# A change to a kernel

A Trainium2 kernel in raw Bass. Each change is traced through the code before it is run; then its result is given, and at the end why.

## The inputs

From the reference program:

~~~python
D_MODEL = 1024
BATCH = 1
SEQ = 512
DEPTH = 2
CHUNK = 64
Q_BLOCK = 128
N_BUCKETS = 32
MAX_DISTANCE = 128
EPS = 1e-6
A_HEADS = D_MODEL // 256
A_QK_DIM = 64
A_V_DIM = 2 * A_QK_DIM
A_WIDTH = A_HEADS * A_V_DIM
CONV_CH = D_MODEL // 2
CONV_WIDTH = 31
EVEN_IN = 3 * A_WIDTH + 2 * CONV_CH
GLA_HEADS = 4
GLA_KEY = D_MODEL // 2
GLA_VAL = D_MODEL
GLA_DK = GLA_KEY // GLA_HEADS
GLA_DV = GLA_VAL // GLA_HEADS
GATE_RANK = 16
GATE_TAU = 16.0
ODD_IN = 2 * GLA_KEY + 2 * GLA_VAL + GATE_RANK
PEER_HEADS = 8
N_KEYS = 128
N_EXPERTS = N_KEYS * N_KEYS
PEER_TOPK = 16
PEER_KEY_DIM = 256
PEER_HALF = PEER_KEY_DIM // 2
TOKEN_BLOCK = 128
kernel_name = "hybrid_diffattn_conformer_gla_peer"
_drawn_inputs = setup_inputs
def setup_inputs(seed: int = 0) -> dict:
    key = jax.random.key(seed)
    ks = iter(jax.random.split(key, 32))
    f32 = jnp.float32
    n_even = (DEPTH + 1) // 2
    n_odd = DEPTH // 2
    def nrm(shape, scale):
        return jax.random.normal(next(ks), shape, f32) * scale
    def gain(shape):
        return 1.0 + nrm(shape, 0.02)
    return {
        "x": nrm((BATCH, SEQ, D_MODEL), 1.0),
        "rel_bias": nrm((N_BUCKETS, A_HEADS), 0.1),
        "ln_mix": gain((DEPTH, D_MODEL)),
        "ln_ffn": gain((DEPTH, D_MODEL)),
        "even_w_in": nrm((n_even, D_MODEL, EVEN_IN), D_MODEL ** -0.5),
        "lam_q1": nrm((n_even, A_QK_DIM), 0.1),
        "lam_k1": nrm((n_even, A_QK_DIM), 0.1),
        "lam_q2": nrm((n_even, A_QK_DIM), 0.1),
        "lam_k2": nrm((n_even, A_QK_DIM), 0.1),
        "subln_g": gain((n_even, A_V_DIM)),
        "conv_w": nrm((n_even, CONV_WIDTH, CONV_CH), CONV_WIDTH ** -0.5),
        "conv_b": nrm((n_even, CONV_CH), 0.02),
        "conv_ln_g": gain((n_even, CONV_CH)),
        "conv_ln_b": nrm((n_even, CONV_CH), 0.02),
        "even_w_out": nrm((n_even, A_WIDTH + CONV_CH, D_MODEL), (A_WIDTH + CONV_CH) ** -0.5),
        "odd_w_in": nrm((n_odd, D_MODEL, ODD_IN), D_MODEL ** -0.5),
        "w_gate2": nrm((n_odd, GATE_RANK, GLA_KEY), GATE_RANK ** -0.5),
        "b_gate2": nrm((n_odd, GLA_KEY), 0.1),
        "gla_norm_g": gain((n_odd, GLA_DV)),
        "odd_w_out": nrm((n_odd, GLA_VAL, D_MODEL), GLA_VAL ** -0.5),
        "peer_w_query": nrm((DEPTH, D_MODEL, PEER_HEADS * PEER_KEY_DIM), D_MODEL ** -0.5),
        "peer_sub_keys": nrm((DEPTH, PEER_HEADS, 2, N_KEYS, PEER_HALF), PEER_HALF ** -0.5),
        "peer_u": nrm((DEPTH, N_EXPERTS, D_MODEL), D_MODEL ** -0.5),
        "peer_v": nrm((DEPTH, N_EXPERTS, D_MODEL), 0.25),
        "ln_final": gain((D_MODEL,)),
    }
def setup_inputs(seed=0):
    import zlib
    import numpy as np
    out = dict(_drawn_inputs(seed))
    spreads = {}
    factors = {'lam_q1': 63.302,
     'conv_ln_g': 2.825,
     'conv_ln_b': 3.035,
     'gla_norm_g': 14.551,
     'ln_final': 8.117,
     'ln_ffn': 3.034,
     'subln_g': 2.951}
    for name, (base, spread) in spreads.items():
        noise = np.random.default_rng([zlib.crc32(name.encode()), seed]).standard_normal(out[name].shape)
        drawn = base * np.exp(spread * noise) if base else spread * noise
        out[name] = __import__('jax').numpy.asarray(drawn.astype(out[name].dtype))
    for name, factor in factors.items():
        out[name] = (out[name] * factor).astype(out[name].dtype)
    return out
~~~

## The kernel

This version passes the check below. Parts that the changes do not touch are left out, as marked.

~~~python
import math
from contextlib import ExitStack
import numpy as np
import concourse.bass as bass
from concourse import mybir
F32 = mybir.dt.float32
BF16 = mybir.dt.bfloat16
U32 = mybir.dt.uint32
ALU = mybir.AluOpType
ACT = mybir.ActivationFunctionType
AX = mybir.AxisListType.X
P = 128
D = 1024
T = 512
KD = D // P
TT = T // P
# ... lines 17 to 19 left out
QK = 64
# ... lines 21 to 24 left out
CHUNK = 64
# ... lines 26 to 28 left out
TAU = 16.0
PH = 8
TOPK = 16
NK = 128
REL = 640
TPG = 4
NG = NK // TPG
STREAM = 2 * NK
RING = 8
CHK = 32
GT = 1
TD = T - GT * P
DT = TT - GT
NCK = TD // CHK
# ... lines 43 to 51 stand in the diff
C_CONVW = C_SUBG + 1
C_CONVB = C_CONVW + CT * TAPS
C_LNG = C_CONVB + CT
C_LNB = C_LNG + CT
C_GLAG = C_LNB + CT
C_LAM = C_GLAG + 2
NCOL = C_LAM + 4
K_ID = 0
# ... lines 60 to 67 left out
A_XS = 16384
A_PICK = 20480
A_X = A_PICK + 3 * TT * P
A_GR = A_X + 4096 + 3072 + 256
A_SMALL = A_GR + 2 * TPG * TD
A_RING = A_SMALL + 2176
# ... lines 74 to 80 stand in the diff
    skew_d = nc.dram_tensor("skew_scratch", [HEADS, P, REL], F32).ap()
    with ExitStack() as ctx:
        def sb(name, shape, dt=F32):
            return ctx.enter_context(nc.sbuf_tensor(name, shape, dt))
        def sem(name):
            return ctx.enter_context(nc.semaphore(name))
        x = sb("x_res", [P, TT, D])
        xnT = sb("xnT", [P, KD, T])
        xnh = sb("xnh", [P, KD, TD], BF16)
        xnl = sb("xnl", [P, KD, TD], BF16)
# ... lines 91 to 113 left out
        ps = ctx.enter_context(nc.psum_tensor("ps", [P, 8, 512], F32))
        def view(at, *shape):
            n = int(np.prod(shape))
            v = arena[:, at:at + n]
            if len(shape) == 1:
                return v
            names = "abcd"[:len(shape)]
            return v.rearrange(f"p ({' '.join(names)}) -> p {' '.join(names)}", **dict(zip(names[1:], shape[1:])))
        def viewb(at, *shape):
            n = int(np.prod(shape)) // 2
            v = arena[:, at:at + n].bitcast(BF16)
            names = "abcd"[:len(shape)]
            return v.rearrange(f"p ({' '.join(names)}) -> p {' '.join(names)}", **dict(zip(names[1:], shape[1:])))
        ident = const[:, K_ID:K_ID + P]
# ... lines 128 to 132 left out
        hi = viewb(A_HI, RING, D)
        lo = viewb(A_LO, RING, D)
        xs = view(A_XS, TT, D)
        xg = xs[:, 0]
        hst = [view(A_XS + D + TPG * TD * s, TPG, TD) for s in range(2)]
        hsf = [view(A_XS + D + TPG * TD * s, TPG * TD) for s in range(2)]
        picks = view(A_PICK, 3, TT, P)
        pk = viewb(A_GR + TPG * TD, 4, TD)
# ... lines 141 to 173 left out
        qk_w = view(A_X, KD * 2 * P + 2 * NK)
# ... lines 175 to 178 left out
        sc = view(o + 1024, TT, 2, NK)
        sc2 = view(o + 2048, TT, 2, NK)
# ... lines 181 to 192 left out
        ex = view(o + 512, TT * PH, TOPK)
        esm = view(o + 1024, TT * PH)
        erc = view(o + 1056, TT * PH)
        gt = view(o + 1088, TT, P)
        pos = [view(o + 1600 + 64 * s, TT * TOPK) for s in range(3)]
        eidx = view(o + 1792, P).bitcast(U32)
        hg = view(o + 1920, P)
        cf = view(o + 2048, P)
        assert o + 2176 <= A_RING
# ... lines 202 to 209 stand in the diff
        f_g = view(0, D)
        f_y = view(4096, TT, D)
        consts_in = sem("consts_in")
        x_in = [sem(f"x_in{tt}") for tt in range(TT)]
        lnf_in = sem("lnf_in")
# ... lines 215 to 267 left out
        tile_used = sem("tile_used")
        gelu_done = sem("gelu_done")
        h_out = [sem(f"h_out{s}") for s in range(2)]
# ... lines 271 to 275 left out
        topk_done = sem("topk_done")
        ge_sub = sem("ge_sub")
        ge_exp = sem("ge_exp")
        ge_ready = sem("ge_ready")
        pick_tr = sem("pick_tr")
        pick_i = sem("pick_i")
        oh_ready = sem("oh_ready")
        g_built = sem("g_built")
        g_read = sem("g_read")
        g_out = [sem(f"g_out{s}") for s in range(2)]
        gh_in = [sem(f"gh_in{s}") for s in range(2)]
        cf_ready = sem("cf_ready")
        chi_ready = sem("chi_ready")
        clo_ready = sem("clo_ready")
# ... lines 290 to 305 left out
        def _(sp):
# ... lines 307 to 320 left out
            def peer_loads(L):
                T0, G0 = STREAM * L, 2 * NG * L
# ... lines 323 to 326 left out
                def head_load(h):
                    sp.wait_ge(s_done, h + (PH * L + 1))
                    sp.dma_start(qk_w, wq_d[L, h]).then_inc(wq_in, 16)
                def stream_load(src, g, s):
                    sp.wait_ge(hi_ready, T0 + TPG * (g - 1))
                    sp.wait_ge(lo_ready, T0 + TPG * (g - 1))
                    sp.dma_start(rawf[s], src).then_inc(raw_in[s], 16)
                with sp.Fori(0, PH) as h:
                    head_load(h)
                    for s in range(2):
                        stream_load(u_d[L, h * 2 + (2 + s)], h * 2 + (2 + s), s)
                with sp.Fori(PH, 2 * PH - 1) as h:
# ... lines 339 to 361 stand in the diff
            sp.dma_start(skew_d.rearrange("h p r -> p h r"), m_tab).then_inc(tab_out, 16)
            sp.wait_ge(tab_out, 16)
            skewed = bass.AP(skew_d.tensor, P - 1, [[REL - 1, P], [P * REL, HEADS], [1, T]])
            sp.dma_start(m_bias, skewed).then_inc(bias_in, 16)
            for b in range(2, NB0):
# ... lines 367 to 372 left out
            sp.wait_ge(tile_used, STREAM + RING)
# ... lines 374 to 386 left out
        def _(pool):
            pool.memset(m_up[:, :, 0:TAPS - 1], 0.0).then_inc(pool_prep, 1)
            def gather(L, g):
# ... lines 390 to 392 left out
                if g < P and g % TOPK == 0:
                    pool.wait_ge(eidx_ready, PH * L + g // TOPK + 1)
                at = bass.IndirectOffsetOnAxis(ap=eidx[:, g % P:g % P + 1], axis=0)
                pool.indirect_dma_start(ring[n % NBUF], None, ur_d[L] if g < P else vr_d[L], at).then_inc(gat_in[n % NBUF], 16)
            for g in range(2 * P):
                gather(0, g)
            pool.wait_ge(tile_used, STREAM + RING)
# ... lines 400 to 404 left out
        def _(act):
            act.sem_inc(g_read, 2)
            act.sem_inc(gelu_done, 2)
            for s in range(2):
                act.dma_start(prime[s:s + 1], const_d[s:s + 1, 0:P]).then_inc(h_out[s], 16)
                act.dma_start(prime[2 + s:3 + s], const_d[s:s + 1, 0:P]).then_inc(g_out[s], 16)
            for s in range(2):
                act.wait_ge(h_out[s], 16)
                act.wait_ge(g_out[s], 16)
            def norm(k):
# ... lines 415 to 421 left out
                act.activation(std[:], ss[:], ACT.Sqrt, bias=epsc[:], scale=1.0 / D).then_inc(norm_std, 1)
            def norm_out(k):
                for kd in range(KD):
                    act.wait_ge(xt_done, KD * k + kd + 1)
                    act.activation(xnT[:, kd], ps[:, kd % 2], ACT.Copy,
                                   scale=cols[:, C_GAIN + KD * k + kd:C_GAIN + KD * k + kd + 1]).then_inc(xt_out, 1)
            unit = [0]
            def unit_out(dst, func=ACT.Copy, scale=1.0, rows=P):
# ... lines 430 to 432 left out
                act.activation(dst, ps[0:rows, j % 2], func, scale=scale).then_inc(p_free, 1)
            def mixer0():
# ... lines 435 to 437 left out
                act.activation(lame[:], ps[:, 7, 0:2], ACT.Exp).then_inc(setup_ev, 1)
# ... lines 439 to 454 left out
                def evac(u):
# ... lines 456 to 459 left out
                    act.activation(m_pT[:, u % 2, 0:n], ps[:, 6, 0:n], ACT.Copy).then_inc(pt_out, 1)
# ... lines 461 to 463 left out
                    act.activation(m_ao[:, u // HEADS, (u % HEADS) * DV:(u % HEADS + 1) * DV],
                                   ps[:, 7, (u % 2) * DV:(u % 2 + 1) * DV], ACT.Copy)
# ... lines 466 to 470 left out
                for u in range(16):
# ... lines 472 to 476 left out
                    if u == 8:
                        act.wait_ge(st_done, 2)
                        act.activation(m_std, ps[:, 1], ACT.Sqrt, bias=epsc[:], scale=1.0 / (CT * P)).then_inc(cstd_ready, 1)
                    if u == 11:
                        for ct in range(CT):
                            act.wait_ge(cn_ready, ct + 1)
                            act.activation(m_cat[:, CT + ct], m_y[:, ct], ACT.Silu, bias=cols[:, C_LNB + ct:C_LNB + ct + 1],
                                           scale=cols[:, C_LNG + ct:C_LNG + ct + 1]).then_inc(conv_out, 1)
                act.drain()
                act.activation(hstd[:], hss[:], ACT.Sqrt, bias=epsc[:], scale=1.0 / DV).then_inc(hstd_ready, 1)
            def mixer1():
# ... lines 488 to 490 left out
                for tt in range(TT):
# ... lines 492 to 494 left out
                    act.activation(g_rl[:, tt], ps[:, j % 2], ACT.Relu, scale=-1.0)
                    act.activation(g_ab[:, tt], ps[:, j % 2], ACT.Abs).then_inc(p_free, 1)
                act.drain()
                act.activation(g_ab, g_ab, ACT.Exp, scale=-1.0)
                act.drain()
                act.activation(g_ab, g_ab, ACT.Ln, bias=1.0).then_inc(lg_abs, 1)
                for h in range(HEADS):
                    unit_out(g_qT[:, h], scale=float(P) ** -0.5)
                for tt in range(TT):
                    unit_out(g_dec[:, tt], ACT.Exp, scale=-1.0 / TAU)
# ... lines 505 to 507 left out
                act.activation(dcy[:].rearrange("p h c -> p (h c)"), ps[:, j % 2, 0:HEADS * NCH], ACT.Exp,
                               scale=-1.0 / TAU).then_inc(p_free, 1)
# ... lines 510 to 523 left out
                act.activation(hstd[:], hss[:], ACT.Sqrt, bias=epsc[:], scale=1.0 / DVG).then_inc(hstd_ready, 1)
            def split_hi(n, s, first):
                if first is not None:
                    act.wait_ge(raw_in[s // TPG], first)
                act.wait_ge(tile_used, n + 1)
                act.activation(hi[:, s], raw[s // TPG][:, s % TPG], ACT.Copy).then_inc(hi_ready, 1)
            def peer(L):
                T0, G0 = STREAM * L, 2 * NG * L
                norm(2 * L + 1)
                norm_out(2 * L + 1)
                def ahead(n):
                    split_hi(T0 + n, n % RING, 8 * G0 + 16 * (n // RING + 1) if n % TPG == 0 else None)
                for n in range(TPG):
                    ahead(n)
                def tile(n, between=None):
# ... lines 539 to 545 stand in the diff
                    act.activation(hst[c % 2][:, n % TPG], ps[:, n % 2, 0:TD], ACT.Gelu_apprx_tanh).then_inc(gelu_done, 1)
                def h_store(c):
                    act.wait_ge(gelu_done, NK * L + TPG * (c + 1) + 2)
                    act.dma_start(h_d[c], hsf[c % 2]).then_inc(h_out[c % 2], 16)
                def queries_out(h):
                    act.wait_ge(q_done, h + (PH * L + 1))
                    act.activation(qT.rearrange("p a b -> p (a b)"), ps[:, 2:4].rearrange("p a b -> p (a b)"),
                                   ACT.Copy).then_inc(q_out, 1)
                def scores_out(h):
                    act.wait_ge(s_done, h + (PH * L + 2))
# ... lines 556 to 600 stand in the diff
            peer(0)
            mixer1()
            peer(1)
            norm(4)
        @block.vector
        def _(dve):
            dve.sem_inc(topk_done, 1)
            dve.sem_inc(clo_ready, 2)
# ... lines 609 to 612 left out
            dve.tensor_scalar(subg[:], cols[:, C_SUBG:C_SUBG + 1], 1.0 - LAM_INIT, None, ALU.mult)
            dve.tensor_tensor(lamp[:, 0:1], cols[0:QK, C_LAM:C_LAM + 1], cols[0:QK, C_LAM + 1:C_LAM + 2], ALU.mult)
            dve.tensor_tensor(lamp[:, 1:2], cols[0:QK, C_LAM + 2:C_LAM + 3], cols[0:QK, C_LAM + 3:C_LAM + 4], ALU.mult)
            for h in range(HEADS):
                last = dve.tensor_scalar(m_rbb[0:32, h], ones[0:32], relb[:, h:h + 1], None, ALU.mult)
            last.then_inc(prep, 1)
            def norm(k):
# ... lines 620 to 622 left out
                for tt in range(TT):
                    dve.tensor_scalar((m_xs if k == 0 else xs)[:, tt], x[:, tt], rstd[:, tt:tt + 1], None, ALU.mult).then_inc(xs_ready, 1)
# ... lines 625 to 635 left out
            def mixer0():
# ... lines 637 to 642 left out
                for pair in ((0, 1), (2, 3)):
                    for ct in pair:
                        dve.wait_ge(p_free, 4 * (ct // 2) + ct % 2 + 3)
                        u = m_up[:, ct, TAPS - 1:]
                        dve.tensor_tensor(u, u, m_sig[:, ct], ALU.mult)
                    for j in range(TAPS):
                        dve.drain()
                        for ct in pair:
                            w = cols[:, C_CONVW + ct * TAPS + j:C_CONVW + ct * TAPS + j + 1]
                            u = m_up[:, ct, j:j + T]
                            if j == 0:
                                last = dve.tensor_scalar(m_y[:, ct], u, w, cols[:, C_CONVB + ct:C_CONVB + ct + 1],
                                                         ALU.mult, ALU.add)
                            else:
                                last = dve.scalar_tensor_tensor(m_y[:, ct], u, w, m_y[:, ct], ALU.mult, ALU.add)
                last.then_inc(conv_done, 1)
                dve.wait_ge(setup_ev, 1)
                dve.scalar_tensor_tensor(nlam[:], lame[:, 1:2], -LAM_INIT, lame[:, 0:1], ALU.add, ALU.subtract)
# ... lines 661 to 663 left out
                def logits(u):
# ... lines 665 to 667 left out
                    for s in range(2):
                        dve.scalar_tensor_tensor(m_e[:, u % 2, s, 0:n], ps[:, 2 + 2 * (u % 2) + s, 0:n], QK ** -0.5,
                                                 m_bias[:, h, T - n:T], ALU.mult, ALU.add).then_inc(l_read, 1)
                    dve.drain()
                    dve.tensor_reduce(nmax[:, u, :], m_e[:, u % 2, :, 0:n], AX, ALU.max, negate=True).then_inc(nm_ready, 1)
                def combine(u):
# ... lines 674 to 680 left out
                    dve.scalar_tensor_tensor(e1, e1, einv[:, u, 0:1], e2, ALU.mult, ALU.add).then_inc(p_ready, 1)
                logits(0)
                for u in range(16):
                    if u == 0:
                        dve.wait_ge(st_done, 1)
                        for ct in range(CT):
                            dve.scalar_tensor_tensor(m_y[:, ct], ps[:, 0], -1.0 / (CT * P), m_y[:, ct],
                                                     ALU.mult, ALU.add).then_inc(yc_ready, 1)
# ... lines 689 to 697 left out
                    if u == 10:
                        for ct in range(CT):
                            dve.tensor_tensor(m_y[:, ct], m_y[:, ct], m_rs, ALU.mult).then_inc(cn_ready, 1)
# ... lines 701 to 703 left out
                for u in range(16):
                    a = m_ao[:, u // HEADS, (u % HEADS) * DV:(u % HEADS + 1) * DV]
                    dve.tensor_scalar(a, a, hrstd[:, u:u + 1], None, ALU.mult).then_inc(heads_ready, 1)
                for h in range(HEADS):
                    dve.wait_ge(tr_done, h + 1)
                    dve.tensor_scalar(m_cat[:, h], ps[:, 2 + h % 2], subg[:, 0:1], None, ALU.mult).then_inc(tr_free, 1)
                project_out(0)
            def mixer1():
# ... lines 712 to 714 left out
                for tt in range(TT):
                    dve.wait_ge(p_free, U0 + 1 + TT + HEADS + TT + 1 + tt + 1)
                    dve.tensor_tensor(g_k[:, tt], g_k[:, tt], g_dec[:, tt], ALU.mult).then_inc(kdec_ready, 1)
                for c in range(NCH):
                    for h in range(HEADS):
# ... lines 720 to 724 left out
                        else:
                            dve.wait_ge(st_ready, HEADS * (c - 1) + h + 1)
                            dve.scalar_tensor_tensor(g_st[:, c, h], g_st[:, c - 1, h], dcy[:, h, c:c + 1], kv,
                                                     ALU.mult, ALU.add).then_inc(st_ready, 1)
                for tt in range(TT):
                    dve.wait_ge(go_ss, HEADS * (tt + 1))
                    dve.wait_ge(p_free, U0 + 1 + TT + HEADS + TT + 1 + TT + 2 * TT + 2 * TT)
                    for b in range(2):
                        g = g_g[:, tt, b * 512:(b + 1) * 512]
                        dve.tensor_tensor(g, g, ps[:, 4 + 2 * (tt % 2) + b], ALU.mult).then_inc(go_out, 1)
# ... lines 735 to 737 left out
                for tt in range(TT):
                    for h in range(HEADS):
                        g = g_g[:, tt, h * DVG:(h + 1) * DVG]
                        dve.tensor_scalar(g, g, hrstd[:, tt * HEADS + h:tt * HEADS + h + 1], None,
                                          ALU.mult).then_inc(heads_ready, 1)
                for kd in range(KD):
                    dve.wait_ge(tr_done, HEADS + kd + 1)
                    dve.tensor_scalar(g_oT[:, kd], ps[:, 2 + kd % 2], cols[:, C_GLAG + kd % 2:C_GLAG + kd % 2 + 1], None,
                                      ALU.mult).then_inc(tr_free, 1)
                project_out(1)
            def split_lo(n, s, first):
# ... lines 749 to 751 left out
                dve.tensor_tensor(lo[:, s], raw[s // TPG][:, s % TPG], hi[:, s], ALU.subtract).then_inc(lo_ready, 1)
            def peer(L):
                T0, G0 = STREAM * L, 2 * NG * L
                norm(2 * L + 1)
                for kd in range(KD):
# ... lines 757 to 759 left out
                    dve.tensor_tensor(xnl[:, kd], xnT[:, kd, GT * P:T], xnh[:, kd], ALU.subtract).then_inc(xn_split, 1)
                def ahead(n):
                    split_lo(T0 + n, n % RING, 8 * G0 + 16 * (n // RING + 1) if n % TPG == 0 else None)
# ... lines 763 to 773 left out
                def dots(count):
                    for _ in range(count):
                        if taken[0] < P:
                            row, g = taken_in()
                            dve.tensor_tensor_reduce(row, row, xg, 1.0, 0.0, ALU.mult, ALU.add,
                                                     hg[:, g:g + 1]).then_inc(gat_free, 1)
                            if taken[0] == P:
                                dve.drain().then_inc(hg_ready, 1)
                def sums(count):
                    for _ in range(count):
                        if taken[0] < 2 * P:
                            row, g = taken_in()
                            dve.scalar_tensor_tensor(x[:, 0], row, cf[:, g:g + 1], x[:, 0], ALU.mult, ALU.add).then_inc(gat_free, 1)
                            dve.drain()
                for h in range(PH):
                    pairs = [(tt, s) for tt in range(TT) for s in range(2)]
                    ahead(RING * h + 4)
                    ahead(RING * h + 5)
                    if h:
                        dots(HEAD_DOTS // 2)
                    dve.wait_ge(s_out, h + (PH * L + 1))
                    ahead(RING * h + 6)
# ... lines 796 to 805 left out
                    ahead(RING * h + 7)
# ... lines 807 to 809 left out
                    for first, rows, width in ((0, 4, TOPK), (4, TOPK - 4, 4)):
                        a = val[:, :, 0, first:first + rows].unsqueeze(3).to_broadcast([P, TT, rows, width])
                        b = val[:, :, 1, 0:width].unsqueeze(2).to_broadcast([P, TT, rows, width])
                        at = 0 if first == 0 else 80
                        dve.tensor_tensor(cand[:, :, at:at + rows * width].rearrange("p t (a b) -> p t a b", a=rows),
# ... lines 815 to 818 left out
                    ahead(RING * h + 8)
# ... lines 820 to 826 left out
                    ahead(RING * h + 9)
# ... lines 828 to 830 left out
                    dve.tensor_copy(picks[:, 2, :, h * TOPK:(h + 1) * TOPK], cval)
                    dve.drain()
                    ci = cidx.rearrange("p a k -> p (a k)").bitcast(U32)
                    side, shift, low = [p.bitcast(U32) for p in pos]
                    dve.tensor_scalar(side, ci, 6, None, ALU.logical_shift_right)
                    dve.drain()
                    dve.tensor_scalar(shift, side, -2.0, 4.0, ALU.mult, ALU.add)
                    dve.tensor_scalar(low, side, -12.0, 15.0, ALU.mult, ALU.add)
                    dve.drain()
                    dve.tensor_tensor(side, ci, shift, ALU.logical_shift_right)
                    dve.tensor_tensor(rank[1].bitcast(U32), ci, low, ALU.bitwise_and)
                    ahead(RING * h + 10)
# ... lines 843 to 845 left out
                    for s in range(2):
# ... lines 847 to 852 left out
                        dve.tensor_tensor(mul.rearrange("p (a k) r -> p a k r", a=TT), e4, ix, ALU.mult)
                        if s == 0:
                            ahead(RING * h + 11)
                        dve.drain()
                        last = dve.tensor_reduce(picks[:, s, :, h * TOPK:(h + 1) * TOPK],
                                                 mul.rearrange("p (a k) r -> p a k r", a=TT), AX, ALU.add)
                    last.then_inc(topk_done, 1)
                    dve.drain()
# ... lines 861 to 872 stand in the diff
                dve.reciprocal(erc, esm)
# ... lines 874 to 884 stand in the diff
                    return v.unsqueeze(2).to_broadcast([P, BT // 2, P, 2])
                def hots(b):
                    hot = [oh[:, k, b % 2].rearrange("p (a n c) -> p a n c", n=P, c=2) for k in range(3)]
                    every = iota_2[:].unsqueeze(1).to_broadcast([P, BT // 2, P, 2])
                    dve.wait_ge(g_built, NB * L + b + 1)
                    dve.tensor_tensor(hot[1], every, along(1, b), ALU.is_equal)
                    dve.tensor_tensor(hot[0], every, along(0, b), ALU.is_equal)
# ... lines 892 to 928 stand in the diff
                    dve.wait_ge(out_done, DT * L + tt)
                    xp = x[:, tt].rearrange("p (a b) -> p a b", a=2)
                    dve.tensor_tensor(xp, xp, ps[:, 2 * tt:2 * tt + 2], ALU.add).then_inc(x_new, 1)
            mixer0()
            peer(0)
# ... lines 934 to 939 left out
            for tt in range(TT):
                dve.scalar_tensor_tensor(f_y[:, tt], x[:, tt], rstd[:, tt:tt + 1], f_g, ALU.mult,
                                         ALU.mult).then_inc(xs_ready, 1)
        @block.tensor
        def _(pe):
            pe.sem_inc(tile_used, RING)
# ... lines 946 to 949 left out
            def norm(k):
                for kd in range(KD):
                    if kd >= 2:
                        pe.wait_ge(xt_out, KD * k + kd - 1)
                    for tt in range(TT):
                        if kd == 0:
                            pe.wait_ge(xs_ready, TT * k + tt + 1)
                        last = pe.transpose(ps[:, kd % 2, tt * P:(tt + 1) * P], (m_xs if k == 0 else xs)[:, tt, kd * P:(kd + 1) * P], ident)
# ... lines 958 to 967 left out
            def by_columns(b, c, cols_of=P):
                arrived(b)
                bank = unit_bank()
                at = slice(c * P, c * P + cols_of)
                for kd in range(KD):
                    last = pe.matmul(bank[0:cols_of], wblk[b % 2][:, kd, at], xnT[:, kd], start=kd == 0, stop=kd == KD - 1)
                last.then_inc(p_done, 1)
            def by_tokens(b, tt):
                arrived(b)
                bank = unit_bank()
                at = slice(tt * P, (tt + 1) * P)
                for kd in range(KD):
                    last = pe.matmul(bank, xnT[:, kd, at], wblk[b % 2][:, kd], start=kd == 0, stop=kd == KD - 1)
                last.then_inc(p_done, 1)
            def project_out(b0, src, order):
                for dh in range(2):
                    b = b0 + dh
                    arrived(b)
                    for tt in range(TT):
# ... lines 987 to 990 left out
                        at = slice(tt * P, (tt + 1) * P)
                        for n, (kd, done, count) in enumerate(order):
                            if dh == 0 and tt == 0:
                                pe.wait_ge(done, count)
                            last = pe.matmul(ps[:, j % 2], src[:, kd, at], wblk[b % 2][:, kd], start=n == 0, stop=n == KD - 1)
                        last.then_inc(o_done, 1)
            def mixer0():
# ... lines 998 to 1013 left out
                def logits(u):
# ... lines 1015 to 1018 left out
                    for s in range(2):
                        at = slice(s * QK, (s + 1) * QK)
# ... lines 1021 to 1061 left out
            def mixer1():
# ... lines 1063 to 1090 left out
                for c in range(NCH):
                    at = slice((c % 2) * CHUNK, (c % 2 + 1) * CHUNK)
                    for hp in range(2):
# ... lines 1094 to 1096 left out
                        for h in (2 * hp, 2 * hp + 1):
                            last = pe.matmul(ps[:, 2 + n % 2, (h % 2) * DVG:(h % 2 + 1) * DVG],
                                             g_k[at, c // 2, h * P:(h + 1) * P], g_v[at, c // 2, h * DVG:(h + 1) * DVG],
                                             start=True, stop=True)
                        last.then_inc(kv_done, 1)
                for tt in range(TT):
# ... lines 1103 to 1105 left out
                    for h in range(HEADS):
                        for c in range(2):
                            at = slice(c * CHUNK, (c + 1) * CHUNK)
                            last = pe.matmul(ps[at, 4 + 2 * (tt % 2) + h // 2, (h % 2) * DVG:(h % 2 + 1) * DVG],
# ... lines 1110 to 1112 left out
                for kd in range(KD):
                    for tt in range(TT):
# ... lines 1115 to 1117 left out
                        last = pe.transpose(ps[:, 2 + kd % 2, tt * P:(tt + 1) * P], g_g[:, tt, kd * P:(kd + 1) * P], ident)
                    last.then_inc(tr_done, 1)
                project_out(b + 1, g_oT, [(kd, tr_free, HEADS + kd + 1) for kd in range(KD)])
            def peer(L):
                T0 = STREAM * L
                norm(2 * L + 1)
                pe.wait_ge(xn_split, KD * (L + 1))
                def tile(first, j):
                    n = first + (T0 + j)
                    pe.wait_ge(hi_ready, n + 1)
                    pe.wait_ge(lo_ready, n + 1)
                    pe.wait_ge(gelu_done, first + (NK * L + j + 1))
                    j %= RING
                    for kd in range(KD):
                        uh = hi[:, j, kd * P:(kd + 1) * P]
                        ul = lo[:, j, kd * P:(kd + 1) * P]
                        pe.matmul(ps[:, j % 2, 0:TD], uh, xnh[:, kd], start=kd == 0, stop=False)
                        pe.matmul(ps[:, j % 2, 0:TD], uh, xnl[:, kd], start=False, stop=False)
                        last = pe.matmul(ps[:, j % 2, 0:TD], ul, xnh[:, kd], start=False, stop=kd == KD - 1)
                    last.then_inc(tile_used, 1)
                with pe.Fori(0, PH) as h:
                    tile(h * RING, 0)
                    pe.wait_ge(wq_in, h * 16 + 16 * (PH * L + 1))
                    for s in range(2):
                        at = slice(s * P, (s + 1) * P)
                        for kd in range(KD):
                            last = pe.matmul(ps[:, 2 + s], wq[:, kd, at], xnT[:, kd], start=kd == 0, stop=kd == KD - 1)
                    last.then_inc(q_done, 1)
                    tile(h * RING, 1)
                    pe.wait_ge(q_out, h + (PH * L + 1))
                    for tt in range(TT):
                        for s in range(2):
                            at = (tt * 2 + s) % 4
                            last = pe.matmul(ps[:, 4 + tt // 2, at * P:(at + 1) * P], qT[:, s, tt * P:(tt + 1) * P], sk[:, s],
                                             start=True, stop=True)
# ... lines 1153 to 1168 stand in the diff
                    pe.wait_ge(g_read, n + 1)
                    hot = [oh[:, k, b % 2].rearrange("p (a n c) -> p a n c", n=P, c=2) for k in range(3)]
                    for t in range(BT):
                        g = ps[:, 2 + 2 * (b % 2) + t // 4, (t % 4) * P:(t % 4 + 1) * P]
                        first, high, low = [k[:, t // 2, :, t % 2] for k in hot]
# ... lines 1174 to 1184 stand in the diff
                def group(i, s, end):
                    pe.wait_ge(clo_ready, i * 2 + (NG * L + s + 3))
                    for q in range(TPG):
                        slot = TPG * s + q
                        n = i * RING + (T0 + NK + slot)
                        pe.wait_ge(hi_ready, n + 1)
                        pe.wait_ge(lo_ready, n + 1)
                        for tt in range(DT):
                            ch = chi[s][:, q, tt * P:(tt + 1) * P]
                            cl = clo[s][:, q, tt * P:(tt + 1) * P]
                            for c, v in ((ch, hi), (ch, lo), (cl, hi)):
                                for dh in range(2):
                                    last = pe.matmul(ps[:, 2 + 2 * tt + dh], c, v[:, slot, dh * 512:(dh + 1) * 512],
                                                     start=False, stop=end and q == TPG - 1 and c is cl)
                            if end and q == TPG - 1 and tt < DT - 1:
                                last.then_inc(out_done, 1)
                        last.then_inc(tile_used, 1)
                with pe.Fori(0, NG // 2 - 1) as i:
                    for s in range(2):
                        group(i, s, False)
                group(NG // 2 - 1, 0, False)
                group(NG // 2 - 1, 1, True)
# ... lines 1207 to 1211 left out
def kernel(**inputs):
# ... lines 1213 to 1246 left out
    wq = arr("peer_w_query").reshape(2, KD, P, PH, 2 * P).transpose(0, 3, 2, 1, 4).reshape(2, PH, P, -1)
    sk = arr("peer_sub_keys").transpose(0, 1, 4, 2, 3).reshape(2, PH, P, -1)
    wq = np.concatenate([wq, sk], axis=3)
    u = arr("peer_u").reshape(2, NK, NG, TPG, KD, P).transpose(0, 2, 5, 3, 4, 1).reshape(2, NG, P, TPG * D)
    v0, v1 = arr("peer_v").reshape(2, NK, NG, TPG * D)
# ... lines 1252 to 1256 left out
    for name, a in dict(x=arr("x")[0], cols=cols, const=const, hot=hot, relb=arr("rel_bias"), wmix=wmix, wz=wz,
# ... lines 1258 to 1261 left out
        aps.append(nc.dram_tensor(f"in_{name}", a.shape, mybir.dt.from_np(a.dtype), kind="ExternalInput").ap())
# ... lines 1263 to 1266 left out
~~~

## The check

Each version is built for the chip and then run in the instruction-level simulator with its race detector on. The run must end, and the outputs must be finite and agree with the reference within bounds. A version can fail by a data race, a semaphore race, a deadlock, NaN or inf, wrong values, a read of memory that it has not written, or a refusal by the build. The simulator fills memory that was never written with NaN and refuses most reads of bytes that still belong to an earlier tile.

## Change 1, to the kernel above

~~~diff
--- before.py
+++ after.py
@@ -43,9 +43,11 @@
 BT = 8
 NB = TD // BT
 NBUF = 5
-HEAD_DOTS = 7
+NST = NCK - 2
+B0 = NK // 2 + 8
+HEAD_DOTS = 9
 V_DOTS = 5
-HG_GROUP = 3
+HG_GROUP = 5
 CAND = 128
 C_GAIN = 0
 C_SUBG = C_GAIN + 4 * KD
@@ -74,7 +76,7 @@
 ARENA = A_RING + NBUF * D
 def build(nc, x_d, cols_d, const_d, hot_d, relb_d, wmix_d, wz_d, wg2_d, wq_d, u_d, ur0_d, ur1_d, v0_d, v1_d,
           gffn_d, lnf_d, out_d):
-    gate_d = nc.dram_tensor("gate_scratch", [NG, P, NCK, TPG * CHK], F32).ap()
+    gate_d = nc.dram_tensor("gate_scratch", [NG, P, NST, TPG * CHK], F32).ap()
     h_d = nc.dram_tensor("h_scratch", [NG, P, TPG * TD], F32).ap()
     ur_d, v_d = (ur0_d, ur1_d), (v0_d, v1_d)
     vr_d = [v.rearrange("n g (q d) -> (n g q) d", q=TPG) for v in v_d]
@@ -202,8 +204,8 @@
         gst = [xnT[:].rearrange("p k t -> p (k t)").rearrange("p (g q) -> p g q", g=NG), view(A_X, NG, TPG * CHK)]
         oh = viewb(A_X + 4096, 3, 2, BT * P)
         gr_at = [A_GR, A_GR + TPG * TD]
-        gr = [view(at, NCK, TPG, CHK) for at in gr_at]
-        grf = [view(at, NCK, TPG * CHK) for at in gr_at]
+        gr = [view(at, NST, TPG, CHK) for at in gr_at]
+        grf = [view(at, NST, TPG * CHK) for at in gr_at]
         c_at = [A_X + 4096, A_X + 4096 + TPG * TD]
         chi = [viewb(at, TPG, TD) for at in c_at]
         clo = [viewb(at + TPG * TD // 2, TPG, TD) for at in c_at]
@@ -339,23 +341,22 @@
                     for s in range(2):
                         stream_load(u_d[L, h * 2 + (2 + s)], h * 2 + (2 + s), s)
                 for s in range(2):
-                    stream_load(v_d[L][:, s], NG + s, s)
-                def gh_load(i, s):
-                    g = i * 2 + s
-                    sp.wait_ge(clo_ready, NG * L + g + 1)
-                    sp.dma_start(grf[s][:, 0:NCK - 1], gate_d[g][:, 0:NCK - 1]).then_inc(gh_in[s], 16)
-                    sp.dma_start(hsf[s], h_d[g]).then_inc(gh_in[s], 16)
-                sp.wait_ge(g_out[0], 16 * (NCK // 2 * (L + 1) + 1))
-                sp.wait_ge(g_out[1], 16 * ((NCK // 2 - 1) * (L + 1) + 1))
-                sp.wait_ge(h_out[0], 16 * (16 * (L + 1) + 1))
-                sp.wait_ge(h_out[1], 16 * (16 * (L + 1)))
-                gh_load(0, 0)
-                sp.wait_ge(h_out[1], 16 * (16 * (L + 1) + 1))
-                gh_load(0, 1)
+                    stream_load(v_d[L][:, NG - 2 + s], NG + s, s)
+                def gates_load(g, s):
+                    sp.dma_start(grf[s], gate_d[g]).then_inc(gh_in[s], 16)
+                for s in range(2):
+                    sp.wait_ge(g_out[s], 16 * (NST // 2 * (L + 1) + 1))
+                gates_load(NG - 2, 0)
+                sp.wait_ge(g_read, NB * (L + 1) + 2)
+                gates_load(NG - 1, 1)
+                for s in range(2):
+                    sp.wait_ge(h_out[s], 16 * ((NG // 2 - 1) * (L + 1) + 1))
                 with sp.Fori(0, NG // 2 - 1) as i:
                     for s in range(2):
-                        stream_load(v_d[L][:, i * 2 + (2 + s)], i * 2 + (NG + 2 + s), s)
-                        gh_load(i + 1, s)
+                        stream_load(v_d[L][:, i * 2 + s], i * 2 + (NG + 2 + s), s)
+                        sp.wait_ge(clo_ready, i * 2 + (NG * L + s + 3))
+                        gates_load(i * 2 + s, s)
+                        sp.dma_start(hsf[s], h_d[i * 2 + s]).then_inc(gh_in[s], 16)
             for b in range(2):
                 block_load(b)
             sp.wait_ge(tab_ready, HEADS)
@@ -539,7 +540,7 @@
                     c = n // TPG
                     ahead(n + TPG)
                     if n % TPG == 0:
-                        act.wait_ge(h_out[c % 2], 16 * (16 * L + c // 2 + 1))
+                        act.wait_ge(h_out[c % 2], 16 * ((NG // 2 - 1) * L + c // 2 + 1))
                     if between:
                         between(n // RING)
                     act.wait_ge(tile_used, T0 + n + 1 + RING)
@@ -556,45 +557,45 @@
                     act.wait_ge(topk_done, h + (PH * L + 1))
                     act.activation(sc.rearrange("p a s n -> p (a s n)"), ps[:, 4:6].rearrange("p a b -> p (a b)"),
                                    ACT.Copy).then_inc(s_out, 1)
-                for n in range(NK // 2):
-                    tile(n, {1: queries_out, 2: scores_out}.get(n % RING))
-                    if n % TPG == TPG - 1:
-                        h_store(n // TPG)
-                act.wait_ge(ge_sub, L + 1)
-                act.activation(ex, ex, ACT.Exp).then_inc(ge_exp, 1)
-                for k in range(2):
-                    act.wait_ge(pick_tr, 3 * L + k + 1)
-                    act.activation(pk[:, k], ps[:, 6, 0:TD], ACT.Copy).then_inc(pick_i, 1)
                 def gates_out(b):
                     c, at = b // 4, 2 + 2 * (b % 2)
                     act.wait_ge(g_built, NB * L + b + 3)
                     if b % 4 == 0:
-                        act.wait_ge(g_out[c % 2], 16 * ((NCK // 2 - c % 2) * L + c // 2 + 1))
+                        act.wait_ge(g_out[c % 2], 16 * (NST // 2 * L + c // 2 + 1))
                     act.activation(gst[c % 2].rearrange("p g (q t) -> p (g q) t", q=TPG)[:, :, (b % 4) * BT:(b % 4 + 1) * BT],
                                    ps[:, at:at + 2].rearrange("p a (t n) -> p n (a t)", t=4),
                                    ACT.Copy).then_inc(g_read, 1)
-                    if b % 4 == 3 and c < NCK - 1:
+                    if b % 4 == 3 and c < NST:
                         act.wait_ge(g_read, NB * L + b + 3)
                         act.dma_start(gate_d[:, :, c].rearrange("g p q -> p g q"), gst[c % 2]).then_inc(g_out[c % 2], 16)
-                for n in range(NK // 2, NK):
-                    tile(n)
-                    k, b = n // TPG - NK // 2 // TPG, n % TPG
-                    if b < 3:
-                        gates_out(3 * k + b)
-                    if n % TPG == TPG - 1:
-                        h_store(n // TPG)
-                def group(g):
-                    s = g % 2
-                    act.wait_ge(cf_ready, NG * L + g + 1)
-                    act.wait_ge(tile_used, T0 + NK + TPG * (g + 1))
+                def high(k):
+                    s = k % 2
+                    act.wait_ge(cf_ready, NG * L + k + 1)
+                    act.wait_ge(tile_used, T0 + NK + TPG * (k + 1))
                     act.activation(chi[s].rearrange("p a b -> p (a b)"), hst[s].rearrange("p a b -> p (a b)"),
                                    ACT.Copy).then_inc(chi_ready, 1)
-                    if g + 1 < NG:
+                for n in range(NK):
+                    tile(n, {1: queries_out, 2: scores_out}.get(n % RING) if n < NK // 2 else None)
+                    if B0 <= n < B0 + NB:
+                        gates_out(n - B0)
+                    if n % TPG == TPG - 1 and n // TPG < NG - 2:
+                        h_store(n // TPG)
+                    if n == NK // 2 + 3:
+                        act.wait_ge(pick_tr, 3 * L + 1)
+                        act.activation(pk[:, 0], ps[:, 6, 0:TD], ACT.Copy)
+                        act.wait_ge(pick_tr, 3 * L + 2)
+                        act.activation(pk[:, 1], ps[:, 5, 0:TD], ACT.Copy).then_inc(pick_i, 1)
+                        act.wait_ge(ge_sub, L + 1)
+                        act.activation(ex, ex, ACT.Exp).then_inc(ge_exp, 1)
+                    if n == NK - 2:
+                        high(0)
+                for k in range(NG):
+                    if k:
+                        high(k)
+                    if k + 1 < NG:
                         for q in range(TPG):
-                            ahead(NK + TPG * (g + 1) + q)
-                for g in range(NG):
-                    group(g)
-                    if g == HG_GROUP:
+                            ahead(NK + TPG * (k + 1) + q)
+                    if k == HG_GROUP:
                         act.wait_ge(hg_ready, L + 1)
                         act.activation(hg, hg, ACT.Gelu_apprx_tanh).then_inc(hg_act, 1)
             mixer0()
@@ -861,12 +862,13 @@
                     at = slice(h * TOPK, (h + 1) * TOPK)
                     dve.scalar_tensor_tensor(eidx[:, at], picks[:, 0, 0, at], float(NK), picks[:, 1, 0, at],
                                              ALU.mult, ALU.add).then_inc(eidx_ready, 1)
-                    if h:
+                    if 0 < h < PH - 1:
                         dots(HEAD_DOTS - HEAD_DOTS // 2)
                 dve.drain()
                 pv = picks[:, 2].rearrange("p a (h k) -> p (a h) k", h=PH)
                 top = pv[:, :, 0:1].to_broadcast([P, TT * PH, TOPK])
                 dve.tensor_tensor(ex, pv, top, ALU.subtract).then_inc(ge_sub, 1)
+                ahead(NK // 2 + 4)
                 dve.wait_ge(ge_exp, L + 1)
                 dve.tensor_reduce(esm, ex, AX, ALU.add)
                 dve.drain()
@@ -874,11 +876,13 @@
                 dve.drain()
                 dve.tensor_tensor(gt.rearrange("p a (h k) -> p (a h) k", h=PH), ex,
                                   erc.unsqueeze(2).to_broadcast([P, TT * PH, TOPK]), ALU.mult).then_inc(ge_ready, 1)
+                ahead(NK // 2 + 5)
+                ahead(NK // 2 + 6)
                 dve.wait_ge(pick_tr, 3 * L + 3)
                 dve.tensor_copy(pk[:, 2], ps[:, 7, 0:TD])
                 dve.drain()
                 dve.tensor_tensor(pk[:, 3], ps[:, 7, 0:TD], pk[:, 2], ALU.subtract)
-                dve.wait_ge(pick_i, 2 * L + 2)
+                dve.wait_ge(pick_i, L + 1)
                 dve.drain()
                 def along(k, b):
                     v = pk[:, k, b * BT:(b + 1) * BT].rearrange("p (a c) -> p a c", c=2)
@@ -892,37 +896,52 @@
                     dve.drain()
                     dve.tensor_tensor(hot[2], hot[1], along(3, b), ALU.mult)
                     dve.tensor_tensor(hot[1], hot[1], along(2, b), ALU.mult).then_inc(oh_ready, 1)
-                for n in range(NK // 2, NK):
-                    k, b = n // TPG - NK // 2 // TPG, n % TPG
-                    if b < 3:
-                        hots(3 * k + b)
+                def scale(k):
+                    s, g = k % 2, (k + NG - 2) % NG
+                    if k < 2:
+                        dve.wait_ge(gelu_done, NK * L + TPG * (g + 1) + 2)
+                    dve.wait_ge(gh_in[s], (32 * (NG // 2) - 16) * L + 16 + 32 * (k // 2))
+                    h4 = hst[s].rearrange("p q (c t) -> p q c t", t=CHK)
+                    early = h4[:, :, 0:NST]
+                    dve.tensor_tensor(early, early, gr[s].rearrange("p c q t -> p q c t"), ALU.mult)
+                    dve.wait_ge(g_read, NB * (L + 1) + 2)
+                    for c in range(2):
+                        late = h4[:, :, NST + c]
+                        dve.tensor_tensor(late, late, gst[c][:, g].rearrange("p (q t) -> p q t", q=TPG), ALU.mult)
+                    dve.drain().then_inc(cf_ready, 1)
+                def low(k):
+                    dve.wait_ge(chi_ready, NG * L + k + 1)
+                    dve.tensor_tensor(clo[k % 2], hst[k % 2], chi[k % 2], ALU.subtract).then_inc(clo_ready, 1)
+                for n in range(NK // 2 + 3, NK):
+                    if B0 <= n < B0 + NB:
+                        hots(n - B0)
                     ahead(n + TPG)
-                    dots(1)
-                def group(g):
-                    s = g % 2
-                    dve.wait_ge(gh_in[s], 32 * (16 * L + g // 2 + 1))
-                    h4 = hst[s].rearrange("p q (c t) -> p q c t", t=CHK)
-                    early = h4[:, :, 0:NCK - 1]
-                    dve.tensor_tensor(early, early, gr[s][:, 0:NCK - 1].rearrange("p c q t -> p q c t"), ALU.mult)
-                    dve.wait_ge(g_read, NB * (L + 1) + 2)
-                    late = h4[:, :, NCK - 1]
-                    dve.tensor_tensor(late, late, gst[1][:, g].rearrange("p (q t) -> p q t", q=TPG), ALU.mult)
-                    dve.drain().then_inc(cf_ready, 1)
-                    dve.wait_ge(chi_ready, NG * L + g + 1)
-                    dve.tensor_tensor(clo[s], hst[s], chi[s], ALU.subtract).then_inc(clo_ready, 1)
-                    if g + 1 < NG:
+                    if n == NK - 3:
+                        scale(0)
+                    if B0 <= n < B0 + NB:
+                        dots(1 if n % 3 else 0)
+                    elif n >= B0:
+                        dots(2)
+                low(0)
+                for k in range(NG):
+                    if k:
+                        scale(k)
+                        if k > HG_GROUP:
+                            sums(1)
+                        else:
+                            dots(1)
+                        low(k)
+                    if k + 1 < NG:
                         for q in range(TPG):
-                            ahead(NK + TPG * (g + 1) + q)
-                for g in range(NG):
-                    group(g)
-                    if g < HG_GROUP:
-                        dots(V_DOTS)
+                            ahead(NK + TPG * (k + 1) + q)
+                    if k < HG_GROUP:
+                        dots(V_DOTS - 1)
                     else:
-                        if g == HG_GROUP:
+                        if k == HG_GROUP:
                             dve.wait_ge(hg_act, L + 1)
                             dve.tensor_tensor(cf, hg, gt[:, 0], ALU.mult)
                             dve.drain()
-                        sums(V_DOTS)
+                        sums(V_DOTS - 1)
                 assert taken[0] == 2 * P
                 dve.drain().then_inc(x_new, 1)
                 for tt in range(GT, TT):
@@ -1153,16 +1172,19 @@
                     last.then_inc(s_done, 1)
                     for j in range(2, RING):
                         tile(h * RING, j)
-                pe.wait_ge(topk_done, PH * (L + 1) + 1)
-                for k in range(3):
-                    if k == 1:
-                        pe.wait_ge(pick_i, 2 * L + 1)
-                    if k == 2:
+                for j in range(RING):
+                    tile(0, NK // 2 + j)
+                    if j == RING // 2 - 1:
+                        pe.wait_ge(topk_done, PH * (L + 1) + 1)
+                        for k in range(2):
+                            for tt in range(GT, TT):
+                                last = pe.transpose(ps[:, 6 - k, (tt - GT) * P:(tt - GT + 1) * P], picks[:, k, tt], ident)
+                            last.then_inc(pick_tr, 1)
+                    if j == RING // 2:
                         pe.wait_ge(ge_ready, L + 1)
-                    for tt in range(GT, TT):
-                        src = picks[:, k, tt] if k < 2 else gt[:, tt]
-                        last = pe.transpose(ps[:, 6 + k // 2, (tt - GT) * P:(tt - GT + 1) * P], src, ident)
-                    last.then_inc(pick_tr, 1)
+                        for tt in range(GT, TT):
+                            last = pe.transpose(ps[:, 7, (tt - GT) * P:(tt - GT + 1) * P], gt[:, tt], ident)
+                        last.then_inc(pick_tr, 1)
                 def batch(first, b):
                     n = first + (NB * L + b)
                     pe.wait_ge(oh_ready, n + 1)
@@ -1174,11 +1196,12 @@
                         pe.matmul(g, first, high, start=True, stop=False)
                         last = pe.matmul(g, first, low, start=False, stop=True)
                     last.then_inc(g_built, 1)
-                with pe.Fori(0, 2) as i:
-                    for j in range(NK // 4):
-                        tile(i * (NK // 4), NK // 2 + j)
-                        if j % TPG < 3:
-                            batch(i * (NB // 2), j // TPG * 3 + j % TPG)
+                with pe.Fori(0, NB // RING) as i:
+                    for j in range(RING):
+                        tile(i * RING, B0 + j)
+                        batch(i * RING, j)
+                for j in range(RING):
+                    tile(0, NK - RING + j)
                 pe.wait_ge(g_read, NB * (L + 1) + 2)
                 for b in range(2, 8):
                     pe.matmul(ps[:, b], zeros[:, 0:P], zeros[:], start=True, stop=False)
~~~

### Trace

1. The hunks in order.
- Constants: NST = 10, B0 = 72, HEAD_DOTS 9, HG_GROUP 5. `gate_d` and `gr`/`grf` shrink from 12 chunks to 10.
- SP: the V stream starts with groups 30 and 31; `gates_load`; h loads only for groups 0..29; new counts on `gh_in`, `h_out`, `g_out`.
- ACT: h stores stop at c = 29; `gates_out` runs at n = 72..119; `pk` copies come from banks 6 and 5; `high(0)` runs at n = 126.
- DVE: `scale`, `low`, a moved ahead/dots schedule, and one `pick_i` per layer.
- PE: eight tiles with the transposes among them, six trips of eight tiles with batches, then eight tiles.

2. Spaces. `gr` takes 10*4*32 = 1280 words, inside its 1536 slot. `gate_d[g]` is [P,10,128] and `grf[s]` is [P,10,128], so the shapes match. `h4[:, :, 0:NST]` is [P,4,10,32], the same as `gr[s]` rearranged. `late` is [P,4,32] on both sides. `gst[0]` is xnT, 8*512 = 4096 = 32*128 words. All scale operands are in SBUF and legal for VectorE.

3. Does each group meet its own V rows? `g = (k + NG - 2) % NG` gives 30, 31, 0, .., 29. SP streams 30 and 31 as stream groups 32 and 33, then `i*2 + s` as 34.., that is V groups 0..29. PE's `group(i,s)` handles k = 2i+s with slots 4s+q, and 128 % 8 = 0. The order agrees.

4. Gate stores. Chunk c = 0 waits `g_out[0] >= 16`, the prime. Chunk 10 waits 16*(5+1) = 96, which is the prime plus chunks 0,2,4,6,8. Chunk 11 needs the same on `g_out[1]`. Chunks 0..9 are stored by `c < NST`; 10 and 11 stay in `gst[0]` and `gst[1]`, which `scale` reads as `NST + c`. SP waits 16*(5(L+1)+1) on both. L = 1 starts at 16*(5+1), the total L = 0 left.

5. h stores. Fifteen per buffer and layer: c = 30 waits 16*(15+1) = 256, the prime plus 15. Groups 30 and 31 remain in `hst[0]` and `hst[1]`. L = 1, c = 0 waits 256, already reached. `scale(0)` waits gelu_done 4*31+2 = 126, which is two primes plus tiles 0..123; tiles 124..127 write `hst[1]`. `scale(1)` waits 130.

6. `gh_in`. Each layer adds 16 + 15*32 = 496 = 32*16-16, the base used. k = 0 waits 16, k = 2 waits 48, k = 30 waits 496. Can one of the two loads in flight satisfy the wait alone? No: 48 needs both in full, and the following pair waits for `clo_ready` of the group that consumed them. For i = 0, s = 0 the value is NG*L+3, two primes plus `low(0)`, so gr[0] and hst[0] have been read.

7. Is `pk` overwritten early? `pk` starts at A_GR+1536, inside `gr[1]`. `gates_load(NG - 1, 1)` waits `g_read >= 48(L+1)+2`, all 48 evacuations, each behind its batch and so behind `hots`. Closed.

8. `chi[0]` and `clo[0]` lie on `oh` (A_X+4096). `high(0)` at n = 126 waits tile_used T0+132: eight primes plus tiles 0..123. PE issues batch 47 right after tile 119, and the Trainium skill's TensorE page says matmuls complete in program order, so its reads of `oh` are over. DVE's writes to `oh` precede the drained `cf_ready`. For k >= 2, T0+128+4(k+1) means group k-2 is finished on PE. No overlap survives.

9. Bank 5 now takes pick k = 1. Its last user is the scores, read by `scores_out(7)` before DVE's last `topk_done`, on which PE waits. Batch 1 writes banks 4 and 5 only after `oh_ready`; DVE passed `pick_i >= L+1` first, incremented by the bank 5 copy. The earlier bank 6 copy to `pk[:, 0]` precedes it on ACT, a strict FIFO queue by the skill. Bank 7 is read by DVE before any `hots`, hence before the zeroing matmuls.

10. Does the stretch at tiles 64..72 lock?
- The head loop's aheads end at 67, so PE can run tiles 64..67, then transposes after `topk_done` (primed 1, so 8(L+1)+1).
- ACT has issued hi 68..71 in tiles 64..67 before it waits for `pick_tr`.
- DVE increments ge_sub, does lo 68, and waits ge_exp; ACT reaches Exp after pick_tr 3L+2, which PE gives before tile 68.
- PE's tile 68 needs lo 69 in count, that is index 68, already issued, and gelu_done 69 = 2+67, tiles 0..66.
- DVE then gives ge_ready and lo 69, 70; PE transposes gt; DVE's loop from n = 67 does lo 71. The chain moves.

11. Batches. `hots(b)` waits b+1, `gates_out` waits b+3, and PE waits g_read b+1, each primed by two: `act.sem_inc(g_read, 2)` is printed; the g_built prime is left out, but these formulas are unchanged. At n = 72, PE's tile 72 has its lo, batch 0 follows, ACT evacuates after tile 72. At n = 119 the same holds for b = 47. Six trips of eight cover 72..119, then 120..127; ring slots start at 72 % 8 = 0 and 120 % 8 = 0.

12. The turn into V. `stream_load` 32 needs hi/lo 124, and 33 needs 128, given by ahead(127) at n = 123. Only then is `gates_load(30)` issued; DVE wants it at n = 125, after ahead(129). `scale(0)` also needs gates_out(47) at n = 119. ACT at n = 126 gets cf_ready. DVE's `low(0)` follows n = 127. Stream 34 needs 132, given by ahead(131) at n = 127; its h load needs `low(0)`. Stream 35 needs 136, given at k = 0, and its load needs `low(1)`. Stream 36 needs 140, given at k = 1. No cycle.

13. Dots. Heads: 7*4 + 6*5 = 58. Tiles 72..119: 48-16 = 32. Tiles 120..127: 16, total 106. k = 0: 110; k = 1..3: 125; k = 4 reaches 128 and raises hg_ready. ACT waits for it at k = 5, and DVE waits for hg_act there. Sums: 4 + 26*5 = 134, capped at 128, so the assert holds. The body of `taken_in` is left out, but it is not changed.

14. Name check: the head loop assigns a variable `low`, and `def low(k)` rebinds it after that loop in the same function; nothing uses the old value later. `pick_tr` rises 2 then 1, matching 3L+1, 3L+2, 3L+3.

15. xnT as `gst[0]` is now held through all of V. Its next writer is ACT's `norm_out` in the next norm, behind PE transposes of `xs` that DVE writes after its last scale. Safe.

16. No fault found. The riskiest new access is `high(0)` writing chi over `oh` while stage one is still running; `act.wait_ge(tile_used, T0 + NK + TPG * (k + 1))` closes it. The remaining doubt is in the unseen scratch layout. The forecast is that the version passes.

Verdict before the run: it passes the check (chance of passing: 84 in 100).

### Result

The version passed the check. It also gave the right result on a Trainium2 chip.

## Why change 1 passed

A near version deadlocked:

~~~text
DeadlockException: Deadlock detected!
simulate(): machine quiescent with 7 timeline(s) still parked — deadlock:
  Core 0: PE waits for DVE, DVE waits for PE.
  The program has branches, so an instruction said to be still to come may never run.
  Core 0: PE is stuck at I-12280 (EventSemaphore, just before kernel.py:1153): lo_ready (Sem160) is 71 and must be >= 72. DVE I-6921 (TensorTensor, kernel.py:753) would add 1, but comes 4 instructions after I-6915, where DVE is stuck; 440 more instructions would add to it.
[cut]
~~~

From that version to this one:

~~~diff
--- before.py
+++ after.py
@@ -870,5 +870,4 @@
                 dve.tensor_tensor(ex, pv, top, ALU.subtract).then_inc(ge_sub, 1)
                 ahead(NK // 2 + 4)
-                ahead(NK // 2 + 5)
                 dve.wait_ge(ge_exp, L + 1)
                 dve.tensor_reduce(esm, ex, AX, ALU.add)
@@ -878,4 +877,5 @@
                 dve.tensor_tensor(gt.rearrange("p a (h k) -> p (a h) k", h=PH), ex,
                                   erc.unsqueeze(2).to_broadcast([P, TT * PH, TOPK]), ALU.mult).then_inc(ge_ready, 1)
+                ahead(NK // 2 + 5)
                 ahead(NK // 2 + 6)
                 dve.wait_ge(pick_tr, 3 * L + 3)
@@ -1181,8 +1181,9 @@
                                 last = pe.transpose(ps[:, 6 - k, (tt - GT) * P:(tt - GT + 1) * P], picks[:, k, tt], ident)
                             last.then_inc(pick_tr, 1)
-                pe.wait_ge(ge_ready, L + 1)
-                for tt in range(GT, TT):
-                    last = pe.transpose(ps[:, 7, (tt - GT) * P:(tt - GT + 1) * P], gt[:, tt], ident)
-                last.then_inc(pick_tr, 1)
+                    if j == RING // 2:
+                        pe.wait_ge(ge_ready, L + 1)
+                        for tt in range(GT, TT):
+                            last = pe.transpose(ps[:, 7, (tt - GT) * P:(tt - GT + 1) * P], gt[:, tt], ident)
+                        last.then_inc(pick_tr, 1)
                 def batch(first, b):
                     n = first + (NB * L + b)
~~~

The easiest place to break is the stretch from tile 64 to tile 72. There PE needs `lo` tiles from DVE, and DVE needs transposes from PE.

DVE issues `ahead(NK // 2 + 4)` (tile 68) before the `ge_exp` wait, then `ge_ready`, tiles 69 and 70, then `dve.wait_ge(pick_tr, 3 * L + 3)`. Tile 71 comes only after that wait, in `for n in range(NK // 2 + 3, NK)`. So PE must give the third `pick_tr` before its tile 71. `if j == RING // 2:` does this: the `gt` transposes follow tile 68, whose `lo` is already issued. The first two `pick_tr` come after tile 67, so ACT reaches the Exp.

In the near version the `gt` transposes stood after the eight-tile loop. PE stopped with `lo_ready` at 71, needing 72, which is tile 71 of layer 0. DVE was stuck before the subtraction that would add it, likely at the third `pick_tr` wait; the message does not name DVE's semaphore. Each waited for the other.

The rule, that each queue meets its waits in program order, is read from the code, and the message shows the cycle. The moved `ahead(NK // 2 + 5)` does not break the cycle by itself: PE would still wait for tile 71 (that variant: not run).

The trace in hindsight. Step 10 decided it: it runs the queues through tiles 64 to 71 and places the third `pick_tr` before PE needs `lo` 71, the cycle on which the near version stopped. Step 16 instead named `chi` over `oh` as the riskiest access; the near run points to step 10's place. Recounts hold: dots 58, 106, 110, 125, 128; `gh_in` 496 per layer; h stores 256; `tile_used` 132.

Step 11 left the `g_built` prime unseen, step 13 the body of `taken_in`, and step 10 relied on the left-out waits of `split_lo`. The simulator pass settles these for its run, and the separate chip run gave the right result. The "unseen scratch layout" of step 16 caused no failure.

To carry over. When one engine's transposes are placed among tiles that another engine feeds, check that each signal is issued before the first tile whose operand its consumer produces only after waiting for that signal.
